# One hybrid block: adaptive norm, spatial gating and a gated linear recurrence

A Trainium2 kernel in Tile, and a series of changes to it. Each change is traced through the code, then its result is given.

The kernel runs one block over 1,024 prompt tokens and 8 sample tokens: an RMS norm with adaptive scale and shift, a spatial-gating branch, a gated linear recurrence after a convolution, a gated merge of both branches, and an output projection with residual and final norm. Most matrix operands are split into a rounded high part and a low remainder, so TensorE adds several passes into one fp32 PSUM bank, while ScalarE and VectorE evacuate, split and apply gates and GpSimd takes the powers, masks and some copies. Large tensors share 41 SBUF slots of 4,128 bytes, weights pass through rotating raw, hi and lo buffers, and every PSUM tile is one of eight banks under one tag. In the start-up phase the InOrder wrappers hold ScalarE, VectorE and TensorE to the order of the code. Data dependences, the issue_after edges, the order in which the code first writes tiles of one tag, and the release of a slot or bank after its last access, order much of the rest.

## The inputs

The reference program's inputs, by name, type and shape:

~~~text
x_prompt: float32 [1, 1024, 1024]
x_sample: float32 [8, 1, 1024]
c_prompt: float32 [1, 1024]
c_sample: float32 [8, 1024]
state_rglru_h: float32 [1, 8, 1024]
state_conv: float32 [1, 8, 3, 1024]
w_ada: float32 [1, 1024, 3072]
b_ada: float32 [1, 3072]
norm_g: float32 [1, 1024]
w_in: float32 [1, 1024, 7168]
v_norm_g: float32 [1, 1024]
w_s: float32 [1, 8, 128, 128]
b_s: float32 [1, 8, 128]
conv_w: float32 [1, 4, 1024]
conv_b: float32 [1, 1024]
w_rg_a: float32 [1, 16, 64, 64]
b_rg_a: float32 [1, 1024]
w_rg_x: float32 [1, 16, 64, 64]
b_rg_x: float32 [1, 1024]
lam: float32 [1, 1024]
w_pa: float32 [1, 1024, 1024]
w_pb: float32 [1, 1024, 1024]
w_out: float32 [1, 1024, 1024]
final_g: float32 [1024]
~~~

## The kernel

This version passes the check below.

~~~python
from contextlib import ExitStack
import concourse.bass as bass
import concourse.tile as tile
from concourse import mybir
from concourse.masks import make_identity
from concourse._compat import with_exitstack
F32 = mybir.dt.float32
F32R = mybir.dt.float32r
AF = mybir.ActivationFunctionType
ALU = mybir.AluOpType
P = 128
D = 1024
KT = D // P
NP = 1024
NS = 8
T = NP + NS
NT = NP // P
CH = T // 3
HD = 512
NF = 2
EPS = 1e-6
EVAC_PRIO = 400
C_RG = 8.0
NSLOT = 41
O_U, O_V, O_GA, O_XB, O_GB, O_ZA, O_ZB = (i * D for i in range(7))
V_SH, V_SC, V_NG, V_CB, V_BE, V_BO, V_LAM, V_CW, V_END = 0, 8, 16, 24, 32, 40, 48, 56, 88
class InOrder:
    def __init__(self, tc, eng, on):
        self.tc, self.eng, self.on = tc, eng, on
    def __getattr__(self, name):
        f = getattr(self.eng, name)
        def call(*args, **kwargs):
            ins = f(*args, **kwargs)
            if self.on[0]:
                self.last = self.tc.keep_in_program_order(ins).ins
            return ins
        return call
@with_exitstack
def tile_hybrid_step(
    ctx: ExitStack,
    tc: tile.TileContext,
    x_prompt: bass.AP,
    x_sample: bass.AP,
    c_prompt: bass.AP,
    c_sample: bass.AP,
    state_rglru_h: bass.AP,
    state_conv: bass.AP,
    w_ada: bass.AP,
    b_ada: bass.AP,
    norm_g: bass.AP,
    w_in: bass.AP,
    v_norm_g: bass.AP,
    w_s: bass.AP,
    b_s: bass.AP,
    conv_w: bass.AP,
    conv_b: bass.AP,
    w_rg_a: bass.AP,
    b_rg_a: bass.AP,
    w_rg_x: bass.AP,
    b_rg_x: bass.AP,
    lam: bass.AP,
    w_pa: bass.AP,
    w_pb: bass.AP,
    w_out: bass.AP,
    final_g: bass.AP,
    y_prompt: bass.AP,
    y_sample: bass.AP,
    h_prompt: bass.AP,
    conv_prompt: bass.AP,
    h_sample: bass.AP,
    conv_sample: bass.AP,
    chunk_v_sample: bass.AP,
):
    nc = tc.nc
    in_order = [False]
    V, A, TE = (InOrder(tc, e, in_order) for e in (nc.vector, nc.scalar, nc.tensor))
    G = nc.gpsimd
    const = ctx.enter_context(tc.tile_pool(name="const", bufs=1))
    slots = ctx.enter_context(tc.tile_pool(name="slots", bufs=NSLOT))
    wst = ctx.enter_context(tc.tile_pool(name="wst", bufs=2))
    sml = ctx.enter_context(tc.tile_pool(name="sml", bufs=2))
    psp = ctx.enter_context(tc.tile_pool(name="psp", bufs=8, space=bass.MemoryType.PSUM))
    drm = ctx.enter_context(tc.tile_pool(name="drm", bufs=1, space=bass.MemoryType.DRAM))
    win = w_in[0]
    wada = w_ada[0]
    def ctile(shape, name, dt=F32):
        return const.tile(shape, dt, tag=name, name=name)
    def slot(name, shape=None, dt=F32):
        t = slots.tile([P, T], dt, tag="s", name=name)
        if shape is None:
            return t[:, 0:T]
        n = 1
        for d in shape[1:]:
            n *= d
        v = t[:, 0:n]
        if len(shape) == 3:
            v = v.rearrange("p (a b) -> p a b", a=shape[1])
        elif len(shape) == 4:
            v = v.rearrange("p (a b c) -> p a b c", a=shape[1], b=shape[2])
        return v
    def bank(name):
        return psp.tile([P, HD], F32, tag="ps", name=name)
    def split(hi, lo, src):
        A.activation(hi, src, AF.Copy)
        V.tensor_tensor(lo, src, hi.bitcast(F32), ALU.subtract)
    last_w = [None]
    def load_raw(name, shape, parts):
        raw = wst.tile(shape, F32, tag="raw", name=f"raw_{name}", bufs=3)
        for dst, src in parts(raw):
            last_w[0] = nc.sync.dma_start(out=dst, in_=src).ins
        return raw
    def load_split(name, shape, parts):
        raw = load_raw(name, shape, parts)
        hi = wst.tile(shape, F32R, tag="hi", name=f"hi_{name}")
        lo = wst.tile(shape, F32R, tag="lo", name=f"lo_{name}")
        split(hi[:], lo[:], raw[:])
        return hi, lo
    def load_w(name, w2d, col):
        return load_split(
            name,
            [P, KT, P],
            lambda r: [(r[:], w2d[:, col : col + P].rearrange("(k p) n -> p k n", p=P))],
        )
    def product(name, w, xs):
        hi, lo = w
        for c in range(3):
            ps = bank(f"ps_{name}_{c}")
            sl = slice(c * CH, (c + 1) * CH)
            n = 0
            for k in range(KT):
                xh, xl = xs[k]
                for lhs, rhs in ((hi, xh), (hi, xl), (lo, xh)):
                    TE.matmul(
                        ps[:, :CH], lhs[:, k, :], rhs[:, sl], start=(n == 0), stop=(n == 3 * KT - 1)
                    )
                    n += 1
            yield ps[:, :CH], sl
    ident = ctile([P, P], "ident")
    make_identity(nc, ident)
    nhalf = ctile([P, 2], "nhalf")
    G.memset(nhalf, -0.5)
    wup = bank("wup")
    def warm(n):
        for _ in range(n):
            TE.matmul(wup[:, 0:P], ident, ident, start=True, stop=True)
    pre_act = ctile([P, 2], "pre_act")
    A.activation(pre_act, nhalf, AF.Silu)
    def inv_rms(name, ss, rows, n):
        ms = sml.tile([P, 8], F32, tag="ms", name=f"ms_{name}", bufs=4)
        rs = sml.tile([P, 8], F32, tag="rs", name=f"rs_{name}", bufs=4)
        V.tensor_scalar(ms[:rows, :n], ss, 1.0 / D, EPS, ALU.mult, ALU.add)
        G.tensor_tensor(
            rs[:rows, :n], ms[:rows, :n], nhalf[:rows, 0:1].broadcast_to([rows, n]), ALU.pow
        )
        return rs[:rows, :n]
    crow = sml.tile([72, P], F32, tag="rows", name="crow")
    nc.sync.dma_start(out=crow[0:64, :], in_=c_sample.rearrange("b (k p) -> (b k) p", p=P))
    nc.sync.dma_start(out=crow[64:72, :], in_=c_prompt.rearrange("b (k p) -> (b k) p", p=P))
    def ada_parts(kt, half):
        rows = wada[half * HD : (half + 1) * HD]
        return lambda r: [
            (
                r[:, :, j * P : (j + 1) * P],
                rows[:, j * D + kt * P : j * D + (kt + 1) * P].rearrange("(k p) n -> p k n", p=P),
            )
            for j in range(2)
        ]
    def ada_raw(kt):
        out = []
        for q in range(2):
            if kt < 8:
                raw = slot(f"raw_ada{kt}_{q}", [P, 4, 2 * P])
            else:
                raw = wst.tile([P, 4, 2 * P], F32, tag="raw", name=f"raw_ada{kt}_{q}", bufs=3)
            for dst, src in ada_parts(kt, q)(raw):
                last_w[0] = nc.sync.dma_start(out=dst, in_=src).ins
            out.append(raw)
        return out
    adas = {}
    def ada_hi(kt, q):
        hi = wst.tile([P, 4, 2 * P], F32R, tag="hi", name=f"hi_ada{kt}_{q}")
        A.activation(hi[:], adar[kt][q][:], AF.Copy)
        adas[kt, q] = [hi]
    def ada_lo(kt, q):
        lo = wst.tile([P, 4, 2 * P], F32R, tag="lo", name=f"lo_ada{kt}_{q}")
        V.tensor_tensor(lo[:], adar[kt][q][:], adas[kt, q][0][:].bitcast(F32), ALU.subtract)
        adas[kt, q].append(lo)
    def ada_split(kt, q):
        ada_hi(kt, q)
        ada_lo(kt, q)
    in_order[0] = True
    A.activation(crow, crow, AF.Silu)
    scp = ctile([P, KT, 42], "scp", F32R)
    scf = ctile([P, KT, 10], "scf")
    G.memset(scp[:].bitcast(F32), 0.0)
    psc = bank("psc")
    TE.transpose(psc[:, 0:72], crow, ident[0:72, 0:72])
    pscv = psc[:, 0:72].rearrange("p (b k) -> p k b", b=9)
    V.tensor_copy(scf[:, :, 0:9], pscv)
    A.activation(scp[:, :, 0:9], pscv, AF.Copy)
    V.tensor_tensor(scp[:, :, 32:41], pscv, scp[:, :, 0:9].bitcast(F32), ALU.subtract)
    warm(3)
    junk = ctile([P, D], "junk", mybir.dt.bfloat16)
    def x_src(tt):
        return x_prompt[0, tt * P : (tt + 1) * P, :] if tt < NT else x_sample[:, 0, :]
    xts = {}
    def x_load(tt):
        xt = xts[tt] = slot(f"x{tt}", [P, D])[0 : P if tt < NT else NS]
        last_w[0] = nc.sync.dma_start(out=xt, in_=x_src(tt)).ins
    xrs = {}
    def x_sq(tt):
        rows = P if tt < NT else NS
        ss = xrs[tt] = sml.tile([P, 1], F32, tag="ssx", name=f"ssx{tt}", bufs=4)[:rows]
        A.activation(junk[:rows], xts[tt], AF.Square, accum_out=ss)
    def x_ms(tt):
        xrs[tt] = inv_rms(f"x{tt}", xrs[tt], P if tt < NT else NS, 1)
    def x_rms(tt):
        x_sq(tt)
        x_ms(tt)
    def x_scale(tt, eng):
        eng.tensor_scalar(xts[tt], xts[tt], xrs[tt], None, ALU.mult)
    vec = ctile([P, V_END], "vec")
    def vec_load(eng, parts):
        a = parts[0][0]
        e = parts[-1][0] + parts[-1][1].shape[0] // P
        vrow = sml.tile([e - a, P], F32, tag="rows", name=f"vrow{a}")
        for off, src in parts:
            if isinstance(src, tuple):
                c0 = src[2]
                with tc.issue_after(last_w[0]):
                    for q in range(2):
                        eng.dma_start(
                            out=vrow[off - a : off - a + KT, 64 * q : 64 * q + 64],
                            in_=src[q].rearrange("(k p) -> k p", p=P)[:, c0 : c0 + 64],
                        )
                continue
            n = src.shape[0] // P
            if eng is not G:
                with tc.issue_after(last_w[0]):
                    eng.dma_start(
                        out=vrow[off - a : off - a + n, :], in_=src.rearrange("(k p) -> k p", p=P)
                    )
                continue
            eng.dma_start(
                out=vrow[off - a : off - a + n, :], in_=src.rearrange("(k p) -> k p", p=P)
            )
        return vrow, a, e
    def vec_fin(vrow, a, e):
        ps = bank(f"vec{a}")
        TE.transpose(ps[:, 0 : e - a], vrow, ident[0 : e - a, 0 : e - a])
        A.activation(vec[:, a:e], ps[:, 0 : e - a], AF.Copy)
    vl0 = vec_load(G, [(V_SH, b_ada[0, 0 : 2 * D]), (V_NG, norm_g[0])])
    adar = {0: ada_raw(0)}
    x_load(0)
    wvr = {}
    def wv_raw(kt):
        raw = wvr[kt] = wst.tile([P, 2, HD], F32, tag="raw", name=f"raw_wv{kt}", bufs=3)
        for half in range(2):
            c0 = O_V + half * HD
            last_w[0] = nc.sync.dma_start(
                out=raw[:, half], in_=win[kt * P : (kt + 1) * P, c0 : c0 + HD]
            ).ins
    wv_raw(0)
    x_load(1)
    adar[1] = ada_raw(1)
    wv_raw(1)
    x_load(2)
    adar[2] = ada_raw(2)
    sc1 = ctile([P, KT], "sc1")
    av = ctile([P, KT, 9], "av")
    sv = ctile([P, KT, 9], "sv")
    adaps = {}
    def ada_mm(kt, q):
        if q == 0:
            adaps[kt] = bank(f"ada{kt}")
        ps = adaps[kt]
        for k in range(4):
            for j, w in enumerate(adas[kt, q]):
                TE.matmul(
                    ps[0:41, 0 : 2 * P],
                    scp[:, 4 * q + k, 0:41],
                    w[:, k, :],
                    start=(q == 0 and k == 0 and j == 0),
                    stop=(q == 1 and k == 3 and j == 1),
                )
    def ada_full(kt, q):
        if q == 0:
            adaps[kt] = bank(f"ada{kt}")
        for k in range(4):
            TE.matmul(
                adaps[kt][0:9, 0 : 2 * P],
                scf[:, 4 * q + k, 0:9],
                adar[kt][q][:, k, :],
                start=(q == 0 and k == 0),
                stop=(q == 1 and k == 3),
            )
    ats = {}
    def ada_at(kt):
        ps = adaps[kt]
        at = ats[kt] = sml.tile([9, 2, P], F32, tag="at", name=f"at{kt}", bufs=1)
        atv = at[:].rearrange("p j n -> p (j n)")
        if kt < NF:
            A.activation(atv, ps[0:9, 0 : 2 * P], AF.Copy)
        else:
            A.activation(atv, ps[32:41, 0 : 2 * P], AF.Copy)
            V.tensor_tensor(atv, ps[0:9, 0 : 2 * P], atv, ALU.add)
    def ada_ss(kt):
        ps, at = adaps[kt], ats[kt]
        p2 = ps[:, 2 * P : HD]
        for j in range(2):
            TE.transpose(p2[:, 16 * j : 16 * j + 9], at[:, j, :], ident[0:9, 0:9])
        V.tensor_scalar(sv[:, kt, :], p2[:, 0:9], vec[:, V_SH + kt : V_SH + kt + 1], None, ALU.add)
        V.tensor_scalar(
            av[:, kt, :],
            p2[:, 16:25],
            sc1[:, kt : kt + 1],
            vec[:, V_NG + kt : V_NG + kt + 1],
            ALU.add,
            ALU.mult,
        )
    h = {}
    def make_ht(kt, t0, n):
        ps = bank(f"ht{kt}_{t0}")
        for j in range(n):
            TE.transpose(ps[:, j * P : (j + 1) * P], xts[t0 + j][:, kt * P : (kt + 1) * P], ident)
        return ps, kt, t0, n
    def put_h(ps, kt, t0, n, mid=None, *args):
        if kt not in h:
            h[kt] = slot(f"hh{kt}", dt=F32R), slot(f"hl{kt}", dt=F32R)
        hh, hl = h[kt]
        sl = slice(t0 * P, (t0 + n) * P)
        pv = ps[:, 0 : n * P]
        a8, s8 = av[:, kt, 8:9], sv[:, kt, 8:9]
        A.activation(hh[:, sl], pv, AF.Identity, bias=s8, scale=a8)
        hf = sml.tile([P, HD], F32, tag="hf", name=f"hf{kt}_{t0}", bufs=1)[:, 0 : n * P]
        V.tensor_scalar(hf, pv, a8, s8, ALU.mult, ALU.add)
        if mid:
            mid(*args)
        V.tensor_tensor(hl[:, sl], hf, hh[:, sl].bitcast(F32), ALU.subtract)
    def make_h(kt, t0, n):
        put_h(*make_ht(kt, t0, n))
    def make_hs():
        ps = bank("hts")
        for kt in range(KT):
            TE.transpose(
                ps[:, kt * NS : (kt + 1) * NS],
                xts[NT][:, kt * P : (kt + 1) * P],
                ident[0:NS, 0:NS],
            )
        pq = ps[:, 0 : KT * NS].rearrange("p (k b) -> p k b", k=KT)
        V.tensor_tensor(pq, pq, av[:, :, 0:8], ALU.mult)
        V.tensor_tensor(pq, pq, sv[:, :, 0:8], ALU.add)
        split(hsp[:, :, 0:8], hsp[:, :, 32:40], pq)
        for kt in range(KT):
            split(h[kt][0][:, NP:T], h[kt][1][:, NP:T], pq[:, kt])
    hsp = ctile([P, KT, 42], "hsp", F32R)
    G.memset(hsp[:].bitcast(F32), 0.0)
    wv = {}
    def wv_hi(kt, half):
        t = slot(f"wv{kt}_{half}", [P, 2, HD], F32R)
        wv[kt, half] = (t[:, 0], t[:, 1])
        return t[:, 0], wvr[kt][:, half]
    def wv_lo(kt, half):
        hi, lo = wv[kt, half]
        V.tensor_tensor(lo, wvr[kt][:, half], hi.bitcast(F32), ALU.subtract)
    def wv_split(kt, half):
        A.activation(*wv_hi(kt, half), AF.Copy)
        wv_lo(kt, half)
    def tok_mm(ps, xhl, whl, k, rows, c0, sl, passes=(0, 1, 2)):
        xh, xl = xhl
        wh, wl = whl
        for j in passes:
            a, b = ((xh, wh), (xh, wl), (xl, wh))[j]
            TE.matmul(
                ps[0:rows, 0 : sl.stop - sl.start],
                a[:, c0 : c0 + rows],
                b[:, sl],
                start=(k == 0 and j == 0),
                stop=(k == KT - 1 and j == 2),
            )
    def packed_mm(ps, pk, whl, k, sl):
        for j, b in enumerate(whl):
            TE.matmul(
                ps[0:41, :],
                pk[:, k, 0:41],
                b[:, sl],
                start=(k == 0 and j == 0),
                stop=(k == KT - 1 and j == 1),
            )
    def unpack(dst, ps, n):
        A.activation(dst, ps[32 : 32 + n, :], AF.Copy)
        V.tensor_tensor(dst, ps[0:n, :], dst, ALU.add)
    h0s = slice(0, HD)
    vps = {}
    def v_mm(kt, tts, half):
        for tt in tts:
            if (tt, half) not in vps:
                vps[tt, half] = bank(f"v{tt}_{half}")
        for j in range(3):
            for tt in tts:
                tok_mm(vps[tt, half], h[kt], wv[kt, half], kt, P, tt * P, h0s, (j,))
    ada_full(0, 0)
    vec_fin(*vl0)
    V.tensor_scalar(sc1, vec[:, V_SC : V_SC + KT], 1.0, None, ALU.add)
    ada_full(0, 1)
    x_rms(0)
    A.activation(*wv_hi(0, 0), AF.Copy)
    ada_at(0)
    x_scale(0, V)
    warm(3)
    ada_ss(0)
    wv_lo(0, 0)
    A.activation(*wv_hi(0, 1), AF.Copy)
    hts = make_ht(0, 0, 1)
    put_h(*hts)
    wv_lo(0, 1)
    x_rms(1)
    v_mm(0, (0,), 0)
    x_scale(1, V)
    v_mm(0, (0,), 1)
    ada_full(1, 0)
    make_h(0, 1, 1)
    ada_full(1, 1)
    wv_split(1, 0)
    wv_split(1, 1)
    ada_at(1)
    x_sq(2)
    v_mm(0, (1,), 0)
    ada_ss(1)
    x_ms(2)
    hts = make_ht(1, 0, 2)
    v_mm(0, (1,), 1)
    put_h(*hts)
    wv_raw(2)
    adar[3] = ada_raw(3)
    wv_raw(3)
    adar[4] = ada_raw(4)
    x_load(3)
    x_scale(2, V)
    ada_split(2, 0)
    v_mm(1, (0, 1), 0)
    ada_split(2, 1)
    hts = make_ht(0, 2, 1)
    v_mm(1, (0,), 1)
    put_h(*hts)
    hts = make_ht(1, 2, 1)
    v_mm(1, (1,), 1)
    put_h(*hts)
    ada_mm(2, 0)
    ada_mm(2, 1)
    v_mm(0, (2,), 0)
    ada_at(2)
    wv_split(2, 0)
    v_mm(0, (2,), 1)
    v_mm(1, (2,), 0)
    ada_ss(2)
    hts = make_ht(2, 0, 3)
    ada_split(3, 0)
    put_h(*hts)
    wv_split(2, 1)
    v_mm(1, (2,), 1)
    ada_split(3, 1)
    for kt in range(2, KT):
        nx = kt + 1 < KT
        if kt == 2:
            v_mm(kt, (0, 1, 2), 0)
        if nx:
            ada_mm(kt + 1, 0)
            ada_mm(kt + 1, 1)
            ada_at(kt + 1)
            if kt + 2 < KT:
                ada_split(kt + 2, 0)
                ada_hi(kt + 2, 1)
        if kt == 2:
            v_mm(kt, (0,), 1)
        else:
            v_mm(kt, (0, 1, 2), 0)
        if nx:
            ada_ss(kt + 1)
            hts = make_ht(kt + 1, 0, 3)
            if kt + 2 < KT:
                ada_lo(kt + 2, 1)
            put_h(*hts, wv_split, kt + 1, 0)
            wv_split(kt + 1, 1)
            if kt + 2 < KT:
                wv_raw(kt + 2)
            if kt + 3 < KT:
                adar[kt + 3] = ada_raw(kt + 3)
            if kt + 2 < 8:
                x_load(kt + 2)
        if kt < 7:
            x_rms(kt + 1)
            x_scale(kt + 1, G)
        else:
            for q in range(2):
                make_h(q, 3, 4)
        v_mm(kt, (1, 2) if kt == 2 else (0, 1, 2), 1)
    in_order[0] = False
    vl1 = vec_load(
        nc.sync,
        [
            (V_CB, conv_b[0]),
            (V_BE, (b_rg_a[0], b_rg_x[0], 0)),
            (V_BO, (b_rg_x[0], b_rg_a[0], 64)),
            (V_LAM, lam[0]),
            (V_CW, conv_w[0].rearrange("w d -> (w d)")),
        ],
    )
    vec_fin(*vl1)
    vg = {}
    ssv = ctile([P, NT, 2], "ssv")
    def v_evac(tt, half, ps):
        for j in range(4):
            g = half * 4 + j
            if g not in vg:
                vg[g] = slot(f"vg{g}", [P, NT, P])
            V.tensor_copy(vg[g][:, tt, :], ps[:, j * P : (j + 1) * P])
        A.activation(junk[:, 0:HD], ps, AF.Square, accum_out=ssv[:, tt, half : half + 1])
    vsr = slot("vsr", [P, D])[0:NS]
    def v_tile(tt, half):
        ps = bank(f"v{tt}_{half}")
        for k in range(KT):
            if tt < NT:
                tok_mm(ps, h[k], wv[k, half], k, P, tt * P, h0s)
            else:
                packed_mm(ps, hsp, wv[k, half], k, h0s)
        if tt < NT:
            v_evac(tt, half, ps)
        else:
            unpack(vsr[:, half * HD : (half + 1) * HD], ps, NS)
    for tt in range(3):
        v_evac(tt, 0, vps[tt, 0])
    for kt in range(KT):
        if 0 < kt < KT - 1:
            make_h(kt + 1, 3, 4)
        v_mm(kt, (3, 4, 5, 6), 0)
    for tt in range(3):
        v_evac(tt, 1, vps[tt, 1])
    for tt in range(3, 7):
        v_evac(tt, 0, vps[tt, 0])
    v_tile(3, 1)
    for kt in range(KT):
        make_h(kt, 7, 1)
    x_load(8)
    x_rms(8)
    x_scale(8, G)
    v_tile(4, 1)
    v_tile(7, 0)
    make_hs()
    v_tile(5, 1)
    v_tile(8, 0)
    v_tile(8, 1)
    vss = ctile([P, 1], "vss")
    A.activation(junk[:NS], vsr, AF.Square, accum_out=vss[:NS])
    rvs = inv_rms("vs", vss[:NS], NS, 1)
    vgb = slot("vgb", [P, D])[0:NS]
    with tc.issue_after(last_w[0]):
        nc.sync.dma_start(out=vgb, in_=v_norm_g[0].partition_broadcast(NS))
    V.scalar_tensor_tensor(vsr, vsr, rvs, vgb, ALU.mult, ALU.mult)
    nc.sync.dma_start(out=chunk_v_sample[0, :, 0, :], in_=vsr)
    wsr = slot("wsr", [P, KT, P])
    bsb = slot("bsb", [P, D])
    with tc.issue_after(last_w[0]):
        nc.sync.dma_start(out=wsr, in_=w_s[0].rearrange("g t s -> t g s"))
        nc.sync.dma_start(out=bsb, in_=b_s[0].rearrange("g t -> (g t)").partition_broadcast(P))
    vgr = sml.tile([KT, P], F32, tag="rows", name="vgr")
    with tc.issue_after(last_w[0]):
        nc.sync.dma_start(out=vgr, in_=v_norm_g[0].rearrange("(k p) -> k p", p=P))
    vst = ctile([P, KT, NS], "vst")
    vgc = ctile([P, KT], "vgc")
    w00 = ctile([P, KT], "w00")
    wsq = []
    def spatial_consts():
        ones1 = sml.tile([1, P], F32, tag="rows", name="ones1")
        G.memset(ones1, 1.0)
        G.affine_select(
            out=wsr,
            in_=wsr,
            pattern=[[0, KT], [-1, P]],
            compare_op=ALU.is_ge,
            fill=0.0,
            base=0,
            channel_multiplier=1,
        )
        pst = bank("pst")
        TE.matmul(pst[:, 80 : 80 + KT], ones1, wsr[0:1, :, 0], start=True, stop=True)
        for k in range(KT):
            TE.transpose(
                pst[:, k * NS : (k + 1) * NS], vsr[0:NS, k * P : (k + 1) * P], ident[0:NS, 0:NS]
            )
        TE.transpose(pst[:, 64 : 64 + KT], vgr, ident[0:KT, 0:KT])
        A.activation(w00, pst[:, 80 : 80 + KT], AF.Copy)
        A.activation(vst, pst[:, 0:64].rearrange("p (k b) -> p k b", k=KT), AF.Copy)
        A.activation(vgc, pst[:, 64 : 64 + KT], AF.Copy)
        for half in range(2):
            wsb = slot(f"wsb{half}", [P, 4, 2 * P], F32R).rearrange("p g (a t) -> p g a t", a=2)
            wsq.append(wsb)
            ps = bank(f"wst{half}")
            for j in range(4):
                TE.transpose(ps[:, j * P : (j + 1) * P], wsr[:, half * 4 + j, :], ident)
            split(wsb[:, :, 0, :], wsb[:, :, 1, :], ps[:, :].rearrange("p (g t) -> p g t", g=4))
    for tt in range(6, NT):
        v_tile(tt, 1)
        if tt == 6:
            spatial_consts()
    ssv1 = ctile([P, NT], "ssv1")
    V.tensor_tensor(ssv1, ssv[:, :, 0], ssv[:, :, 1], ALU.add)
    rsv = ctile([P, NT], "rsv")
    V.tensor_copy(rsv, inv_rms("v", ssv1[:], P, NT))
    vn = {}
    ya, yb, mg = [], [], []
    sas, sbs, xbs, scan_out = {}, {}, {}, {}
    t1s, conv_out = {}, {}
    mad = [drm.tile([P, T], F32, tag=f"mad{m}", name=f"mad{m}") for m in range(KT)]
    ofm = ctile([P, 20, KT], "ofm")
    def v_norm(g):
        vnh, vnl = slot(f"vnh{g}", [P, NT, P], F32R), slot(f"vnl{g}", [P, NT, P], F32R)
        V.tensor_tensor(
            vg[g][:],
            vg[g][:],
            rsv[:].rearrange("p (j o) -> p j o", o=1).broadcast_to([P, NT, P]),
            ALU.mult,
        )
        split(vnh[:], vnl[:], vg[g][:])
        vn[g] = (vnh, vnl)
    def do_ga(g, w):
        t1 = t1s[g] = slot(f"t1_{g}")
        for ps, sl in product(f"ga{g}", w, h):
            A.activation(t1[:, sl], ps, AF.Silu)
    def do_u(g, w):
        t1 = t1s[g]
        for ps, sl in product(f"u{g}", w, h):
            V.tensor_tensor(t1[:, sl], ps, t1[:, sl], ALU.mult)
    def do_sp(g, w):
        t1 = t1s[g]
        vnh, vnl = vn[g]
        t3 = slot(f"t3_{g}")
        wsb = wsq[g // 4][:, g % 4]
        wcat = wsb.rearrange("p a t -> p (a t)")
        for pr in range(4):
            ps = bank(f"sp{g}_{pr}")
            for j in range(2):
                n = pr * 2 + j
                c0 = j * 2 * P
                TE.matmul(ps[:, c0 : c0 + 2 * P], vnh[:, n, :], wcat, start=True, stop=False)
                TE.matmul(
                    ps[:, c0 + P : c0 + 2 * P], vnl[:, n, :], wsb[:, 0, :], start=False, stop=True
                )
            pv = ps[:, :].rearrange("p (j a t) -> p j a t", j=2, a=2)
            tv = t3[:, pr * 2 * P : (pr + 1) * 2 * P].rearrange("p (j t) -> p j t", j=2)
            bv = (
                bsb[:, g * P : (g + 1) * P]
                .rearrange("p (o t) -> p o t", o=1)
                .broadcast_to([P, 2, P])
            )
            V.scalar_tensor_tensor(tv, pv[:, :, 1, :], vgc[:, g : g + 1], bv, ALU.mult, ALU.add)
            V.scalar_tensor_tensor(tv, pv[:, :, 0, :], vgc[:, g : g + 1], tv, ALU.mult, ALU.add)
        V.scalar_tensor_tensor(
            t3[:, NP:T],
            vst[:, g, :],
            w00[:, g : g + 1],
            bsb[:, g * P : g * P + 1].broadcast_to([P, NS]),
            ALU.mult,
            ALU.add,
        )
        V.tensor_tensor(t3[:], t3[:], t1[:], ALU.mult)
        yh, yl = slot(f"yah{g}", dt=F32R), slot(f"yal{g}", dt=F32R)
        split(yh[:], yl[:], t3[:])
        ya.append((yh, yl))
        if g + 1 < KT:
            v_norm(g + 1)
    mark = {}
    def do_za(m, w):
        sa = sas[m] = slot(f"sa{m}")
        for ps, sl in product(f"za{m}", w, h):
            mark["act"] = A.activation(sa[:, sl], ps, AF.Sigmoid).ins
    def do_pa(m, w):
        sa = sas[m]
        for ps, sl in product(f"pa{m}", w, ya):
            V.tensor_tensor(sa[:, sl], ps, sa[:, sl], ALU.mult)
        nc.sync.dma_start(out=mad[m], in_=sa)
    def col(off, i):
        return vec[:, off + i : off + i + 1]
    crg = ctile([P, KT], "crg")
    ncrg = ctile([P, KT], "ncrg")
    pre = ctile([P, KT, NS], "pre")
    sth = ctile([P, 256], "sth")
    h0v = sth[:, 0:64].rearrange("p (b k) -> p k b", b=NS)
    bd = []
    def do_rgconsts(_, w):
        strow = sml.tile([64, P], F32, tag="rows", name="strow")
        srow = [sml.tile([96, P], F32, tag="rows", name=f"srow{j}") for j in range(2)]
        scv = state_conv[0].rearrange("b w (k p) -> (b w k) p", p=P)
        with tc.issue_after(last_w[0]):
            nc.sync.dma_start(
                out=strow, in_=state_rglru_h[0].rearrange("b (k p) -> (b k) p", p=P)
            )
            for j in range(2):
                nc.sync.dma_start(out=srow[j], in_=scv[j * 96 : (j + 1) * 96, :])
            nc.sync.dma_start(out=conv_sample[0, :, 0:2, :], in_=state_conv[0, :, 1:3, :])
        pss = bank("pss")
        TE.transpose(pss[:, 0:64], strow, ident[0:64, 0:64])
        for j in range(2):
            TE.transpose(pss[:, 64 + 96 * j : 160 + 96 * j], srow[j], ident[0:96, 0:96])
        A.activation(sth, pss[:, 0:256], AF.Copy)
        stv = sth[:, 64:256].rearrange("p (b w k) -> p w k b", b=NS, w=3)
        for i in range(KT):
            V.tensor_scalar(
                pre[:, i, :], stv[:, 0, i, :], col(V_CW, i), col(V_CB, i), ALU.mult, ALU.add
            )
            for k in (1, 2):
                V.scalar_tensor_tensor(
                    pre[:, i, :],
                    stv[:, k, i, :],
                    col(V_CW + 8 * k, i),
                    pre[:, i, :],
                    ALU.mult,
                    ALU.add,
                )
        lamv = vec[:, V_LAM : V_LAM + KT]
        le = ctile([P, KT], "le")
        with tc.issue_after(mark["act"]):
            A.activation(le, lamv, AF.Abs)
            A.activation(le, le, AF.Exp, scale=-1.0)
        l1 = ctile([P, KT], "l1")
        V.tensor_scalar(l1, le, 2.0, None, ALU.add)
        V.reciprocal(l1, l1)
        V.tensor_tensor(l1, l1, le, ALU.mult)
        l2 = ctile([P, KT], "l2")
        V.tensor_tensor(l2, l1, l1, ALU.mult)
        l3 = ctile([P, KT], "l3")
        V.tensor_scalar(l3, l2, 1.0 / 15, 1.0 / 13, ALU.mult, ALU.add)
        for n in (11, 9, 7, 5, 3, 1):
            V.tensor_tensor(l3, l3, l2, ALU.mult)
            V.tensor_scalar(l3, l3, 1.0 / n, None, ALU.add)
        V.tensor_tensor(l3, l3, l1, ALU.mult)
        V.tensor_scalar(l3, l3, 2.0, None, ALU.mult)
        V.tensor_scalar(l2, lamv, -1.0, 0.0, ALU.mult, ALU.max)
        V.tensor_tensor(l3, l3, l2, ALU.add)
        V.tensor_scalar(crg, l3, C_RG, None, ALU.mult)
        V.tensor_scalar(ncrg, l3, -C_RG, None, ALU.mult)
        for q in range(2):
            rgw = slot(f"rgw{q}", [P, 4, 4, 64])
            with tc.issue_after(last_w[0]):
                for wr, order in ((w_rg_a, (0, 3)), (w_rg_x, (1, 2))):
                    wv4 = wr[0, 8 * q : 8 * q + 8].rearrange("(i hh) p j -> hh p i j", hh=2)
                    for hd, c in enumerate(order):
                        for r in (0, 64):
                            nc.sync.dma_start(out=rgw[r : r + 64, :, c, :], in_=wv4[hd])
            bd.append(rgw)
        bdt = slot("bdt", [P, 4, 2 * P], F32R)
        bd.append([bdt[:, j, :].rearrange("p (g n) -> p g n", g=2) for j in range(4)])
    def do_xb(i, w):
        xx = slot(f"xb{i}", [P, NP + 3])
        G.memset(xx[:, 0:3], 0.0)
        for ps, sl in product(f"xb{i}", w, h):
            n = min(sl.stop, NP) - sl.start
            with tc.high_priority(offset=EVAC_PRIO):
                A.activation(xx[:, sl.start + 3 : sl.start + 3 + n], ps[:, 0:n], AF.Copy)
                if n < CH:
                    A.activation(ofm[:, 12:20, i], ps[:, n:CH], AF.Copy)
        xbs[i] = xx
    def do_conv(i, w):
        xx = xbs[i]
        xc = slot(f"xc{i}")
        V.tensor_scalar(xc[:, 0:NP], xx[:, 0:NP], col(V_CW, i), col(V_CB, i), ALU.mult, ALU.add)
        for k in (1, 2, 3):
            V.scalar_tensor_tensor(
                xc[:, 0:NP], xx[:, k : k + NP], col(V_CW + 8 * k, i), xc[:, 0:NP], ALU.mult, ALU.add
            )
        V.scalar_tensor_tensor(
            xc[:, NP:T], ofm[:, 12:20, i], col(V_CW + 24, i), pre[:, i, :], ALU.mult, ALU.add
        )
        V.tensor_copy(ofm[:, 1:4, i], xx[:, NP : NP + 3])
        xe, xo = slot(f"xe{i}", dt=F32R), slot(f"xo{i}", dt=F32R)
        for xt, r, q in ((xe, slice(0, 64), slice(64, P)), (xo, slice(64, P), slice(0, 64))):
            V.tensor_copy(xt[r], xc[r])
            V.tensor_tensor(xt[q], xc[r], xt[r].bitcast(F32), ALU.subtract)
        bh, bl = bd[2][i % 2], bd[2][2 + i % 2]
        raw = bd[i // 4][:, i % 4].rearrange("p (g a) j -> p g (a j)", g=2)
        split(bh, bl, raw)
        conv_out[i] = (xc, (xe, xo), bh, bl)
    gates = {}
    def gate(i, hd):
        xc, xs, bh, bl = conv_out[i]
        g = slot(f"gate{hd}_{i}")
        gates.setdefault(i, []).append(g)
        for c in range(3):
            ps = bank(f"rg{i}_{hd}_{c}")
            sl = slice(c * CH, (c + 1) * CH)
            TE.matmul(ps[:, :CH], bh[:, hd, :], xs[hd][:, sl], start=True, stop=False)
            TE.matmul(ps[:, :CH], bl[:, hd, :], xs[hd][:, sl], start=False, stop=True)
            A.activation(g[:, sl], ps[:, :CH], AF.Sigmoid, bias=col((V_BE, V_BO)[hd], i))
        if hd == 1:
            se, so = gates[i]
            r, ig = slot(f"r{i}"), slot(f"ig{i}")
            nc.sync.dma_start(out=ig[0:64], in_=se[64:P])
            nc.sync.dma_start(out=ig[64:P], in_=so[0:64])
            G.tensor_copy(r[0:64], se[0:64])
            G.tensor_copy(r[64:P], so[64:P])
            gates[i] = (r, ig)
    def do_chain(i, w):
        xc = conv_out[i][0]
        r, ig = gates[i]
        if i > 0:
            y_rnn(i - 1, mark["act"])
        V.tensor_tensor(ig[:], ig[:], xc[:], ALU.mult)
        th = slot(f"th{i}")
        A.activation(th, r, AF.Tanh, scale=crg[:, i : i + 1])
        ex = A.activation(r, r, AF.Exp, scale=ncrg[:, i : i + 1])
        sq = slot(f"sq{i}")
        A.activation(sq, r, AF.Square)
        V.scalar_tensor_tensor(th[:], sq[:], 1.0, th[:], ALU.add, ALU.mult)
        mark["act"] = A.activation(th, th, AF.Sqrt).ins
        V.tensor_tensor(ig[:], th[:], ig[:], ALU.mult)
        V.tensor_tensor_scan(th[:, 0:NP], r[:, 0:NP], ig[:, 0:NP], 0.0, ALU.mult, ALU.add)
        V.tensor_tensor(th[:, NP:T], r[:, NP:T], h0v[:, i, :], ALU.mult)
        V.tensor_tensor(th[:, NP:T], th[:, NP:T], ig[:, NP:T], ALU.add)
        V.tensor_copy(ofm[:, 0:1, i], th[:, NP - 1 : NP])
        V.tensor_copy(ofm[:, 4:12, i], th[:, NP:T])
        scan_out[i] = th
    def do_gb(i, w):
        gr = scan_out[i, "g"] = slot(f"gr{i}")
        for c, (ps, sl) in enumerate(product(f"gb{i}", w, h)):
            with tc.high_priority(offset=EVAC_PRIO):
                A.activation(gr[:, sl], ps, AF.Sigmoid)
                V.tensor_tensor(gr[:, sl], ps, gr[:, sl], ALU.mult)
            if c < 2:
                gate(i, c)
        if i + 1 < KT:
            do_conv(i + 1, None)
        do_chain(i, None)
        if i == KT - 1:
            y_rnn(i, mark["act"])
    def y_rnn(i, after):
        gr = scan_out[i, "g"]
        V.tensor_tensor(gr[:], gr[:], scan_out[i][:], ALU.mult)
        yh, yl = slot(f"ybh{i}", dt=F32R), slot(f"ybl{i}", dt=F32R)
        split(yh[:], yl[:], gr[:])
        yb.append((yh, yl))
    def do_zb(m, w):
        sb = sbs[m] = slot(f"sb{m}")
        for ps, sl in product(f"zb{m}", w, h):
            A.activation(sb[:, sl], ps, AF.Copy if m < 2 else AF.Sigmoid)
        if m == 1:
            with tc.issue_after(mark["act"]):
                for q in range(2):
                    A.activation(sbs[q], sbs[q], AF.Sigmoid)
    def do_states(_, w):
        pso = [bank(f"pso{j}") for j in range(2)]
        orow = [sml.tile([96, P], F32, tag="rows", name=f"orow{j}") for j in range(2)]
        ofv = ofm[:].rearrange("p q k -> p (q k)")
        for j, (a, n) in enumerate(((0, 96), (96, 64))):
            TE.transpose(pso[j][0:n, 0:P], ofv[:, a : a + n], ident)
            A.activation(orow[j][0:n, :], pso[j][0:n, 0:P], AF.Copy)
        for dst, a, n in (
            (h_prompt[0].rearrange("b (k p) -> (b k) p", p=P), 0, 8),
            (conv_prompt[0, 0].rearrange("w (k p) -> (w k) p", p=P), 8, 24),
            (h_sample[0].rearrange("b (k p) -> (b k) p", p=P), 32, 64),
        ):
            nc.sync.dma_start(out=dst, in_=orow[0][a : a + n, :])
        for b in range(NS):
            nc.sync.dma_start(
                out=conv_sample[0, b, 2].rearrange("(k p) -> k p", p=P),
                in_=orow[1][b * 8 : b * 8 + 8, :],
            )
    pg = []
    gts = {}
    def do_gate(k, w):
        if k == 0:
            pg.extend((bank("pg0"), bank("pg1")))
        for j, wj in enumerate(w):
            for half in range(2):
                TE.matmul(
                    pg[half][0:41, :],
                    scp[:, k, 0:41],
                    wj[:, half * HD : (half + 1) * HD],
                    start=(k == 0 and j == 0),
                    stop=(k == KT - 1 and j == 1),
                )
        if k == KT - 1:
            gsm = gts["s"] = slot("gsm", [P, D])[0:9]
            gbc = gts["p"] = slot("gbc", [P, D])
            grow = drm.tile([1, D], F32, tag="grow", name="grow")
            nc.sync.dma_start(out=gbc[0:9], in_=b_ada[0, 2 * D : 3 * D].partition_broadcast(9))
            for half in range(2):
                sl = slice(half * HD, (half + 1) * HD)
                unpack(gsm[:, sl], pg[half], 9)
            V.tensor_tensor(gsm, gsm, gbc[0:9], ALU.add)
            nc.sync.dma_start(out=grow, in_=gsm[8:9])
            nc.sync.dma_start(out=gbc, in_=grow[0].partition_broadcast(P))
    def do_pb(m, w):
        ma = slot(f"ma{m}")
        with tc.issue_after(last_w[0]):
            nc.sync.dma_start(out=ma, in_=mad[m])
        sb = sbs[m]
        mh, ml = slot(f"mgh{m}", dt=F32R), slot(f"mgl{m}", dt=F32R)
        for ps, sl in product(f"pb{m}", w, yb):
            V.tensor_tensor(sb[:, sl], ps, sb[:, sl], ALU.mult)
            V.tensor_tensor(sb[:, sl], sb[:, sl], ma[:, sl], ALU.add)
            split(mh[:, sl], ml[:, sl], sb[:, sl])
        split(hsp[:, m, 0:8], hsp[:, m, 32:40], sb[:, NP:T])
        mg.append((mh, ml))
    ops = []
    for g in range(KT):
        ops += [("ga", g), ("u", g), ("sp", g)]
    ops += [("za", 0), ("za", 1)]
    for m in range(KT - 1):
        ops.append(("pa", m))
        if m + 2 < KT:
            ops.append(("za", m + 2))
    ops += [("rgconsts", 0), ("xb", 0), ("conv", 0), ("pa", KT - 1), ("xb", 1)]
    for i in range(KT):
        ops += [("gb", i), ("xb", i + 2) if i + 2 < KT else ("zb", i + 2 - KT)]
    ops += [("zb", m) for m in range(2, KT)]
    ops.append(("states", 0))
    for m in range(KT):
        ops += [("gate", m), ("pb", m)]
    wsrc = {
        "ga": (win, O_GA), "u": (win, O_U), "za": (win, O_ZA), "xb": (win, O_XB),
        "gb": (win, O_GB), "zb": (win, O_ZB), "pa": (w_pa[0], 0), "pb": (w_pb[0], 0),
    }
    todo = [o for o in ops if o[0] in wsrc or o[0] == "gate"]
    ready = {}
    def fetch():
        if not todo:
            return
        kind, i = todo.pop(0)
        if kind == "gate":
            ready[kind, i] = load_split(
                f"gate{i}", [P, D], lambda r: [(r[:], wada[i * P : (i + 1) * P, 2 * D : 3 * D])]
            )
        else:
            w2d, off = wsrc[kind]
            ready[kind, i] = load_w(f"{kind}{i}", w2d, off + i * P)
    wo = {}
    def wo_load(k):
        raw = load_raw(f"wo{k}", [P, D], lambda r: [(r[:], w_out[0][k * P : (k + 1) * P, :])])
        hi, lo = slot(f"woh{k}", [P, D], F32R), slot(f"wol{k}", [P, D], F32R)
        split(hi[:], lo[:], raw[:])
        wo[k] = (hi, lo)
    acts = {
        "ga": do_ga, "u": do_u, "sp": do_sp, "za": do_za, "pa": do_pa, "rgconsts": do_rgconsts,
        "xb": do_xb, "conv": do_conv, "gb": do_gb, "zb": do_zb, "states": do_states, "pb": do_pb,
        "gate": do_gate,
    }
    with tc.issue_after(V.last), tc.issue_after(A.last):
        fetch()
    for kind, i in ops:
        if (kind, i) in ready:
            fetch()
        if (kind, i) == ("ga", 0):
            v_norm(0)
        if (kind, i) == ("pb", KT - 1):
            for k in range(2):
                wo_load(k)
        acts[kind](i, ready.pop((kind, i), None))
    gbc, gsm = gts["p"], gts["s"]
    for k in range(2, KT):
        wo_load(k)
    fgb = slot("fgb", [P, D])
    with tc.issue_after(last_w[0]):
        nc.sync.dma_start(out=fgb, in_=final_g.partition_broadcast(P))
    def y_dst(tt):
        return y_prompt[0, tt * P : (tt + 1) * P, :] if tt < NT else y_sample[:, 0, :]
    def halves(step):
        return [slice(c, c + step) for c in range(0, D, step)]
    xr, ssq = {}, {}
    def residual(tt, ps, sl, n):
        rows = P if tt < NT else NS
        if tt not in xr:
            xr[tt] = slot(f"xr{tt}", [P, D])[0:rows]
            with tc.issue_after(last_w[0]):
                nc.sync.dma_start(out=xr[tt], in_=x_src(tt))
            ssq[tt] = sml.tile([P, 4], F32, tag="sso", name=f"sso{tt}", bufs=4)
        if tt < NT:
            V.tensor_tensor(ps, ps, gbc[:, sl], ALU.mult)
            V.tensor_tensor(xr[tt][:, sl], ps, xr[tt][:, sl], ALU.add)
        else:
            tmp = slot(f"os_{sl.start}", [P, HD])[0:NS]
            unpack(tmp, ps, NS)
            V.tensor_tensor(tmp, tmp, gsm[0:NS, sl], ALU.mult)
            V.tensor_tensor(xr[tt][:, sl], tmp, xr[tt][:, sl], ALU.add)
        A.activation(
            junk[0:rows, sl], xr[tt][:, sl], AF.Square, accum_out=ssq[tt][0:rows, n : n + 1]
        )
        V.tensor_tensor(xr[tt][:, sl], xr[tt][:, sl], fgb[0:rows, sl], ALU.mult)
    def finish(tt, n):
        rows = P if tt < NT else NS
        ss = ssq[tt]
        for j in range(1, n):
            V.tensor_tensor(ss[0:rows, 0:1], ss[0:rows, 0:1], ss[0:rows, j : j + 1], ALU.add)
        rs = inv_rms(f"o{tt}", ss[0:rows, 0:1], rows, 1)
        V.tensor_scalar(xr[tt][:, 0:HD], xr[tt][:, 0:HD], rs, None, ALU.mult)
        A.activation(xr[tt][:, HD:D], xr[tt][:, HD:D], AF.Copy, scale=rs)
        for sl in halves(HD):
            nc.sync.dma_start(out=y_dst(tt)[:, sl], in_=xr[tt][:, sl])
    first = [(tt, half) for tt in range(4) for half in range(2)]
    po = {q: bank(f"o{q[0]}_{q[1]}") for q in first}
    hs = halves(HD)
    for k in range(2):
        for tt, half in first:
            tok_mm(po[tt, half], mg[k], wo[k], k, P, tt * P, hs[half])
    for tt, half in first:
        for k in range(2, KT):
            tok_mm(po[tt, half], mg[k], wo[k], k, P, tt * P, hs[half])
        residual(tt, po[tt, half], hs[half], half)
        if half == 1:
            finish(tt, 2)
    for tt in (8, 4, 5, 6, 7):
        parts = hs if tt != 7 else [slice(0, HD), slice(HD, HD + 256), slice(HD + 256, D)]
        for n, sl in enumerate(parts):
            ps = bank(f"o{tt}_{n}")
            for k in range(KT):
                if tt < NT:
                    tok_mm(ps, mg[k], wo[k], k, P, tt * P, sl)
                else:
                    packed_mm(ps, hsp, wo[k], k, sl)
            residual(tt, ps if tt == NT else ps[:, 0 : sl.stop - sl.start], sl, n)
        finish(tt, len(parts))
_INS = [
    "x_prompt", "x_sample", "c_prompt", "c_sample", "state_rglru_h", "state_conv",
    "w_ada", "b_ada", "norm_g", "w_in", "v_norm_g", "w_s", "b_s", "conv_w", "conv_b",
    "w_rg_a", "b_rg_a", "w_rg_x", "b_rg_x", "lam", "w_pa", "w_pb", "w_out", "final_g",
]
_OUTS = [
    (1, 1024, 1024), (8, 1, 1024), (1, 1, 1024), (1, 1, 3, 1024),
    (1, 8, 1024), (1, 8, 3, 1024), (1, 8, 1, 1024),
]
def kernel(**inputs):
    import numpy as np
    import concourse.bacc as bacc
    from concourse.bass_utils import run_bass_kernel_spmd
    nc = bacc.Bacc("TRN2", target_bir_lowering=False, num_devices=1)
    arrays, args = {}, []
    for name in _INS:
        a = np.ascontiguousarray(inputs[name])
        arrays[f"in_{name}_dram"] = a
        args.append(
            nc.dram_tensor(
                f"in_{name}_dram", a.shape, mybir.dt.from_np(a.dtype), kind="ExternalInput"
            ).ap()
        )
    for i, shape in enumerate(_OUTS):
        args.append(nc.dram_tensor(f"out_{i}_dram", shape, F32, kind="ExternalOutput").ap())
    with tile.TileContext(nc) as tc:
        tile_hybrid_step(tc, *args)
    r = run_bass_kernel_spmd(nc, [arrays], core_ids=[0])
    return tuple(r.results[0][f"out_{i}_dram"] for i in range(len(_OUTS)))
~~~

## The check

Each version is built for the chip and then run in the instruction-level simulator with its race detector on. The run must end, and the outputs must be finite and agree with the reference within bounds. A version can fail by a data race (a PSUM bank conflict among them), a semaphore race, a deadlock, NaN or inf, wrong values, a read of memory that it has not written, or a refusal by the build. The simulator fills memory that was never written with NaN and refuses most reads of bytes that still belong to an earlier tile. Tile gives a tile its slot at its first write; tiles of one tag take their slots in the order in which the code first writes them, while other ready work may be reordered; a deadlock over slots is found when the kernel is built.

## Change 1, to the kernel above

~~~diff
--- before.py
+++ after.py
@@ -332,11 +332,10 @@
         pv = ps[:, 0 : n * P]
         a8, s8 = av[:, kt, 8:9], sv[:, kt, 8:9]
         A.activation(hh[:, sl], pv, AF.Identity, bias=s8, scale=a8)
-        hf = sml.tile([P, HD], F32, tag="hf", name=f"hf{kt}_{t0}", bufs=1)[:, 0 : n * P]
-        V.tensor_scalar(hf, pv, a8, s8, ALU.mult, ALU.add)
+        V.tensor_scalar(pv, pv, a8, s8, ALU.mult, ALU.add)
         if mid:
             mid(*args)
-        V.tensor_tensor(hl[:, sl], hf, hh[:, sl].bitcast(F32), ALU.subtract)
+        V.tensor_tensor(hl[:, sl], pv, hh[:, sl].bitcast(F32), ALU.subtract)
     def make_h(kt, t0, n):
         put_h(*make_ht(kt, t0, n))
     def make_hs():
~~~

put_h drops the hf staging tile and forms the scaled value in place in the PSUM view pv, which the subtraction into hl then reads. Two things are to be checked: whether A.activation has read the transposed values from pv before V.tensor_scalar overwrites them, and whether eight psp banks suffice when each ht bank stays held through mid and the subtraction.

`A.activation(hh[:, sl], pv, AF.Identity, bias=s8, scale=a8)` reads pv, and the next line, `V.tensor_scalar(pv, pv, a8, s8, ALU.mult, ALU.add)`, writes the same bytes. The framework records this write-after-read on the bank and makes VectorE wait for ScalarE, so hh comes from the untouched transposes. The Trainium skill's PSUM page lets VectorE write 4-byte elements to PSUM and take one PSUM input. The output is F32, and the subtraction pairs pv with hh in SBUF.

In the kt loop six vps banks are open, for tiles 0 to 2 in two halves; adaps[kt + 1] is the seventh and ht the eighth. `mid` is `wv_split`, which takes no bank. The next bank takers, `ada_mm(kt + 2, 0)` where kt + 2 is below KT and then the next `make_ht`, stand after the subtraction in the code. They reuse the banks freed by `ada_ss(kt + 1)` and by that subtraction, so each wait points backwards. Later, three half-1 banks and v3_0 to v6_0 make seven, leaving the eighth for ht. Every request is met.

Verdict: it passes the check.

Result: the version passed the check.

## Change 2, to the kernel above

~~~diff
--- before.py
+++ after.py
@@ -297,7 +297,7 @@
     ats = {}
     def ada_at(kt):
         ps = adaps[kt]
-        at = ats[kt] = sml.tile([9, 2, P], F32, tag="at", name=f"at{kt}", bufs=1)
+        at = ats[kt] = sml.tile([9, 2, P], F32, tag="at", name=f"at{kt}")
         atv = at[:].rearrange("p j n -> p (j n)")
         if kt < NF:
             A.activation(atv, ps[0:9, 0 : 2 * P], AF.Copy)
~~~

ada_at no longer passes bufs=1 for its at tile, so tag at takes the sml pool's default of two buffers. Two things are to be checked: whether the SBUF left beside slots, wst, const and the other sml tags holds a second at buffer, and whether ada_ss(kt) still reads the at tile that ada_at(kt) wrote.

One at tile is 2 × 128 × 4 = 1,024 bytes per partition. The slots take 41 × 4,128 = 169,248 bytes, and wst holds three raw, two hi and two lo buffers of 4,096 bytes, 28,672 in all. With every tile rounded up to 32 bytes, const comes to 9,184. The sml pool holds ms, rs, ssx and sso at 128 each, rows at 1,024, hf at 2,048 and two at buffers at 2,048, together 5,632. The sum is 212,736. The Trainium skill's SBUF page gives about 208 KiB usable, 212,992 bytes, so the second buffer fits.

`ats[kt]` stores the tile that `ada_at(kt)` writes, and `ada_ss(kt)` takes it back by the same key. ScalarE fills it, VectorE adds rows 0 to 8 of the bank in place when kt is at least 2, and the two transposes read it after those writes. The tile of kt + 2 gets its buffer only after the transposes of kt, which stand earlier in TensorE's kept order. Each transpose therefore reads the values of its own kt.

Verdict: it passes the check.

Result: the version passed the check.

## Change 3, to the kernel above

~~~diff
--- before.py
+++ after.py
@@ -31,9 +31,7 @@
         f = getattr(self.eng, name)
         def call(*args, **kwargs):
             ins = f(*args, **kwargs)
-            if self.on[0]:
-                self.last = self.tc.keep_in_program_order(ins).ins
-            return ins
+            return self.tc.keep_in_program_order(ins) if self.on[0] else ins
         return call
 @with_exitstack
 def tile_hybrid_step(
@@ -544,10 +542,14 @@
     x_load(8)
     x_rms(8)
     x_scale(8, G)
+    for tt in range(3, 7):
+        v_evac(tt, 0, vps[tt, 0])
+    for tt in range(3):
+        v_evac(tt, 1, vps[tt, 1])
+    v_tile(7, 0)
+    v_tile(3, 1)
+    make_hs()
     v_tile(4, 1)
-    v_tile(7, 0)
-    make_hs()
-    v_tile(5, 1)
     v_tile(8, 0)
     v_tile(8, 1)
     vss = ctile([P, 1], "vss")
@@ -573,6 +575,16 @@
     def spatial_consts():
         ones1 = sml.tile([1, P], F32, tag="rows", name="ones1")
         G.memset(ones1, 1.0)
+        pst = bank("pst")
+        TE.matmul(pst[:, 80 : 80 + KT], ones1, wsr[0:1, :, 0], start=True, stop=True)
+        for k in range(KT):
+            TE.transpose(
+                pst[:, k * NS : (k + 1) * NS], vsr[0:NS, k * P : (k + 1) * P], ident[0:NS, 0:NS]
+            )
+        TE.transpose(pst[:, 64 : 64 + KT], vgr, ident[0:KT, 0:KT])
+        A.activation(w00, pst[:, 80 : 80 + KT], AF.Copy)
+        A.activation(vst, pst[:, 0:64].rearrange("p (k b) -> p k b", k=KT), AF.Copy)
+        A.activation(vgc, pst[:, 64 : 64 + KT], AF.Copy)
         G.affine_select(
             out=wsr,
             in_=wsr,
@@ -582,16 +594,6 @@
             base=0,
             channel_multiplier=1,
         )
-        pst = bank("pst")
-        TE.matmul(pst[:, 80 : 80 + KT], ones1, wsr[0:1, :, 0], start=True, stop=True)
-        for k in range(KT):
-            TE.transpose(
-                pst[:, k * NS : (k + 1) * NS], vsr[0:NS, k * P : (k + 1) * P], ident[0:NS, 0:NS]
-            )
-        TE.transpose(pst[:, 64 : 64 + KT], vgr, ident[0:KT, 0:KT])
-        A.activation(w00, pst[:, 80 : 80 + KT], AF.Copy)
-        A.activation(vst, pst[:, 0:64].rearrange("p (k b) -> p k b", k=KT), AF.Copy)
-        A.activation(vgc, pst[:, 64 : 64 + KT], AF.Copy)
         for half in range(2):
             wsb = slot(f"wsb{half}", [P, 4, 2 * P], F32R).rearrange("p g (a t) -> p g a t", a=2)
             wsq.append(wsb)
@@ -599,9 +601,9 @@
             for j in range(4):
                 TE.transpose(ps[:, j * P : (j + 1) * P], wsr[:, half * 4 + j, :], ident)
             split(wsb[:, :, 0, :], wsb[:, :, 1, :], ps[:, :].rearrange("p (g t) -> p g t", g=4))
-    for tt in range(6, NT):
+    for tt in range(5, NT):
         v_tile(tt, 1)
-        if tt == 6:
+        if tt == 5:
             spatial_consts()
     ssv1 = ctile([P, NT], "ssv1")
     V.tensor_tensor(ssv1, ssv[:, :, 0], ssv[:, :, 1], ALU.add)
@@ -944,8 +946,7 @@
         "xb": do_xb, "conv": do_conv, "gb": do_gb, "zb": do_zb, "states": do_states, "pb": do_pb,
         "gate": do_gate,
     }
-    with tc.issue_after(V.last), tc.issue_after(A.last):
-        fetch()
+    fetch()
     for kind, i in ops:
         if (kind, i) in ready:
             fetch()
~~~

The change removes InOrder.last and the first fetch's issue_after guards, adds second evacuations of seven vps banks and a second v_tile(3, 1), moves v_tile(5, 1) into the last loop, and builds pst before affine_select. Two things are to be checked: whether the vps banks survive until their second v_evac with psp able to progress, and whether w00 is right when read from unmasked wsr.

Banks v0_1, v1_1, v2_1 and v3_0 to v6_0 are each read by two `v_evac` calls. A bank is released only after all its accessors, so seven stay held until the second reads. The eighth serves ht2_3 to ht7_3, the first v3_1 and ht0_7 to ht7_7 in turn; their consumers need no other bank. The second `v_evac` copies the same sums into the same vg columns and rewrites the same ssv entry, then frees the seven for `v_tile(7, 0)` and what follows. Half 1 is written for tiles 0 to 2, 3, 4 and, by `range(5, NT)`, 5 to 7; half 0 for 0 to 2, 3 to 6 and 7. All 16 ssv entries exist.

The pst matmul reads `wsr[0:1, :, 0]`, partition 0 and column 0. `affine_select` keeps elements where partition minus column is at least 0, and 0 − 0 passes, so masking leaves those values unchanged; its write waits for the matmul's read. The dropped `issue_after` lines only held the first fetch's split behind the last kept ScalarE and VectorE instructions, and no remaining line reads `V.last` or `A.last`. w00 is right.

Verdict: it passes the check.

Result: the version passed the check.

## Change 4, on top of change 3

~~~diff
--- before.py
+++ after.py
@@ -295,7 +295,7 @@
     ats = {}
     def ada_at(kt):
         ps = adaps[kt]
-        at = ats[kt] = sml.tile([9, 2, P], F32, tag="at", name=f"at{kt}", bufs=1)
+        at = ats[kt] = sml.tile([9, 2, P], F32, tag="at", name=f"at{kt}")
         atv = at[:].rearrange("p j n -> p (j n)")
         if kt < NF:
             A.activation(atv, ps[0:9, 0 : 2 * P], AF.Copy)
@@ -330,11 +330,10 @@
         pv = ps[:, 0 : n * P]
         a8, s8 = av[:, kt, 8:9], sv[:, kt, 8:9]
         A.activation(hh[:, sl], pv, AF.Identity, bias=s8, scale=a8)
-        hf = sml.tile([P, HD], F32, tag="hf", name=f"hf{kt}_{t0}", bufs=1)[:, 0 : n * P]
-        V.tensor_scalar(hf, pv, a8, s8, ALU.mult, ALU.add)
+        V.tensor_scalar(pv, pv, a8, s8, ALU.mult, ALU.add)
         if mid:
             mid(*args)
-        V.tensor_tensor(hl[:, sl], hf, hh[:, sl].bitcast(F32), ALU.subtract)
+        V.tensor_tensor(hl[:, sl], pv, hh[:, sl].bitcast(F32), ALU.subtract)
     def make_h(kt, t0, n):
         put_h(*make_ht(kt, t0, n))
     def make_hs():
@@ -532,12 +531,6 @@
         if 0 < kt < KT - 1:
             make_h(kt + 1, 3, 4)
         v_mm(kt, (3, 4, 5, 6), 0)
-    for tt in range(3):
-        v_evac(tt, 1, vps[tt, 1])
-    for tt in range(3, 7):
-        v_evac(tt, 0, vps[tt, 0])
-    v_tile(3, 1)
-    for kt in range(KT):
         make_h(kt, 7, 1)
     x_load(8)
     x_rms(8)
~~~

The change gives at the default buffer count, replaces hf by in-place arithmetic on pv, deletes the earlier evacuations and first v_tile(3, 1), and moves make_h(kt, 7, 1) into the v_mm loop. Two things are to be checked: whether make_h always obtains a psp bank while seven vps banks are open, and whether the SBUF pools fit with two at buffers and no hf.

After tiles 0 to 2 are evacuated for half 0, the open banks are v0_1, v1_1, v2_1 and v3_0 to v6_0, seven of eight. Every `make_h` in the loop uses the eighth: transposes fill it, ScalarE reads it into hh, VectorE rewrites pv and then subtracts hh. The write waits for ScalarE's read, and the subtraction has one PSUM input. None of these steps needs a further bank, so each ht bank is freed for the next. The single remaining `v_evac` of each of these seven banks comes after the loop. Tiles 0 to 7 are still evacuated in both halves, since `v_tile(3, 1)`, `v_tile(4, 1)` and `range(5, NT)` complete half 1.

Removing hf gives back 512 × 4 = 2,048 bytes per partition in sml, and a second at buffer costs 2 × 128 × 4 = 1,024. The pool is 1,024 bytes smaller than in the version it starts from, and slots, wst and const are the same size. `ats[kt]` keeps the tile by kt, so `ada_ss(kt)` reads its own. SBUF fits. x8 is now first written before vg4 to vg7; the last transposes of x3 to x7, all in the v_mm loop, free the five slots that these tiles need.

Verdict: it passes the check.

Result: the version passed the check.

## Change 5, on top of change 3

~~~diff
--- before.py
+++ after.py
@@ -394,9 +394,7 @@
         for tt in tts:
             if (tt, half) not in vps:
                 vps[tt, half] = bank(f"v{tt}_{half}")
-        for j in range(3):
-            for tt in tts:
-                tok_mm(vps[tt, half], h[kt], wv[kt, half], kt, P, tt * P, h0s, (j,))
+            tok_mm(vps[tt, half], h[kt], wv[kt, half], kt, P, tt * P, h0s)
     ada_full(0, 0)
     vec_fin(*vl0)
     V.tensor_scalar(sc1, vec[:, V_SC : V_SC + KT], 1.0, None, ALU.add)
@@ -417,18 +415,17 @@
     x_scale(1, V)
     v_mm(0, (0,), 1)
     ada_full(1, 0)
+    ada_full(1, 1)
     make_h(0, 1, 1)
-    ada_full(1, 1)
+    ada_at(1)
     wv_split(1, 0)
-    wv_split(1, 1)
-    ada_at(1)
-    x_sq(2)
+    x_rms(2)
     v_mm(0, (1,), 0)
     ada_ss(1)
-    x_ms(2)
     hts = make_ht(1, 0, 2)
     v_mm(0, (1,), 1)
     put_h(*hts)
+    wv_split(1, 1)
     wv_raw(2)
     adar[3] = ada_raw(3)
     wv_raw(3)
@@ -532,12 +529,6 @@
         if 0 < kt < KT - 1:
             make_h(kt + 1, 3, 4)
         v_mm(kt, (3, 4, 5, 6), 0)
-    for tt in range(3):
-        v_evac(tt, 1, vps[tt, 1])
-    for tt in range(3, 7):
-        v_evac(tt, 0, vps[tt, 0])
-    v_tile(3, 1)
-    for kt in range(KT):
         make_h(kt, 7, 1)
     x_load(8)
     x_rms(8)
~~~

The change runs each tile's three passes together in v_mm, reorders the start-up around ada_full(1, 1) and wv_split(1, 1), deletes the earlier evacuations and first v_tile(3, 1), and moves make_h(kt, 7, 1) into the loop. Two things are to be checked: whether wv[1, 1] is written before any v_mm reads it, and whether make_h can obtain a bank beside seven open vps banks.

`wv_split(1, 1)` now stands after the put_h of `make_ht(1, 0, 2)`. The first reader of wv[1, 1] is `v_mm(1, (0,), 1)`, which comes after `v_mm(1, (0, 1), 0)` and so after the split. The raw tag has three buffers: raw_wv2 takes the third, raw_wv3 takes that of raw_wv0, and raw_wv1 stays until its split has read it. `ada_full(1, 1)` closes the ada1 group before `ada_at(1)` copies it. In v_mm each tile has its own bank, and `start=(k == 0 and j == 0)` still opens each group on its first pass, so running three passes per tile adds the same terms.

Beside the seven banks v0_1 to v2_1 and v3_0 to v6_0, one bank remains. Each `make_h` fills it with transposes, and ScalarE and VectorE read it into hh and hf. hf is freed by the subtraction into hl, and no step asks for another bank. The `make_h(kt, 7, 1)` calls find x7 scaled at kt = 6 of the earlier loop and h[kt] created. Each obtains the bank in turn. x8 is now first written before vg4 to vg7; the last transposes of x3 to x7, all in this loop, free the five slots that these tiles need.

Verdict: it passes the check.

Result: the version passed the check.

## Change 6, to the kernel above

~~~diff
--- before.py
+++ after.py
@@ -544,10 +544,14 @@
     x_load(8)
     x_rms(8)
     x_scale(8, G)
+    for tt in range(3, 7):
+        v_evac(tt, 0, vps[tt, 0])
+    for tt in range(3):
+        v_evac(tt, 1, vps[tt, 1])
+    v_tile(7, 0)
+    v_tile(3, 1)
+    make_hs()
     v_tile(4, 1)
-    v_tile(7, 0)
-    make_hs()
-    v_tile(5, 1)
     v_tile(8, 0)
     v_tile(8, 1)
     vss = ctile([P, 1], "vss")
~~~

The change adds a second evacuation of seven vps banks and a second v_tile(3, 1), places v_tile(7, 0) and make_hs among them, and removes the v_tile(5, 1) call there. Two things are to be checked: whether the vps banks keep their sums until the second v_evac without stalling psp, and whether every token tile's vg and ssv entries are written in both halves before v_norm and ssv1 read them.

The seven banks v0_1, v1_1, v2_1 and v3_0 to v6_0 now have a second reader, so each is released only after its second `v_evac`. Meanwhile the eighth bank serves the first v3_1 and then ht0_7 to ht7_7, one after another, and none of those needs another bank. No matmul writes the seven in between. The second copies put the same values in the same vg columns, the banks are freed, and `v_tile(7, 0)` proceeds. This place holds.

Half 1 is evacuated for tiles 0 to 2 from vps, for tile 3 twice, for tile 4 by `v_tile(4, 1)`, and for tiles 6 and 7 by `for tt in range(6, NT):`. The removed `v_tile(5, 1)` was the only half-1 call for tile 5; vps holds only its half 0. Thus `ssv[:, 5, 1]`, one of 16 entries per partition, is never written, and `V.tensor_tensor(ssv1, ssv[:, :, 0], ssv[:, :, 1], ALU.add)` reads it. Column 5 of vg4 to vg7 is missing too, but `v_norm` needs rsv, computed from ssv1, so ssv is met first.

Verdict: it reads memory that it has not written, or goes out of bounds.

Result: the version read memory that it had not written, or went out of bounds.

~~~text
RuntimeError: Attempt to read data for sbuf tensor ssv_802 (id: 153) accessed memory that's partially uninitialized
~~~

## Change 7, on top of change 3

~~~diff
--- before.py
+++ after.py
@@ -429,33 +429,33 @@
     hts = make_ht(1, 0, 2)
     v_mm(0, (1,), 1)
     put_h(*hts)
+    wv_split(1, 1)
     wv_raw(2)
     adar[3] = ada_raw(3)
     wv_raw(3)
     adar[4] = ada_raw(4)
     x_load(3)
+    warm(0)
+    ada_split(2, 0)
     x_scale(2, V)
-    ada_split(2, 0)
     v_mm(1, (0, 1), 0)
     ada_split(2, 1)
+    ada_mm(2, 0)
     hts = make_ht(0, 2, 1)
-    v_mm(1, (0,), 1)
+    v_mm(1, (0, 1), 1)
     put_h(*hts)
-    hts = make_ht(1, 2, 1)
-    v_mm(1, (1,), 1)
-    put_h(*hts)
-    ada_mm(2, 0)
     ada_mm(2, 1)
+    make_h(1, 2, 1)
+    ada_at(2)
     v_mm(0, (2,), 0)
-    ada_at(2)
     wv_split(2, 0)
     v_mm(0, (2,), 1)
-    v_mm(1, (2,), 0)
     ada_ss(2)
     hts = make_ht(2, 0, 3)
-    ada_split(3, 0)
     put_h(*hts)
     wv_split(2, 1)
+    v_mm(1, (2,), 0)
+    ada_split(3, 0)
     v_mm(1, (2,), 1)
     ada_split(3, 1)
     for kt in range(2, KT):
@@ -464,6 +464,8 @@
             v_mm(kt, (0, 1, 2), 0)
         if nx:
             ada_mm(kt + 1, 0)
+            if kt + 2 < KT:
+                ada_split(kt + 2, 0)
             ada_mm(kt + 1, 1)
             ada_at(kt + 1)
             if kt + 2 < KT:
@@ -532,12 +534,6 @@
         if 0 < kt < KT - 1:
             make_h(kt + 1, 3, 4)
         v_mm(kt, (3, 4, 5, 6), 0)
-    for tt in range(3):
-        v_evac(tt, 1, vps[tt, 1])
-    for tt in range(3, 7):
-        v_evac(tt, 0, vps[tt, 0])
-    v_tile(3, 1)
-    for kt in range(KT):
         make_h(kt, 7, 1)
     x_load(8)
     x_rms(8)
~~~

The change reorders the start-up, adds a second wv_split(1, 1) and an ada_split(kt + 2, 0) between the two ada_mm calls, deletes the earlier evacuations, and moves make_h(kt, 7, 1) into the loop. Two things are to be checked: whether the two-buffer hi and lo tags can serve the repeated ada_split in program order, and whether make_h can obtain a bank beside seven open vps banks.

At `ada_mm(kt + 1, 0)` the two hi buffers hold (kt + 1, 0) and (kt + 1, 1). The added `ada_split(kt + 2, 0)` takes the buffer that this call has just finished reading. After `ada_mm(kt + 1, 1)` both buffers come free for the second split and `ada_hi(kt + 2, 1)`, because the first pair's only reader is its own subtraction. The lo tag moves the same way. Every wait is on an earlier line, and `adas[kt, q] = [hi]` rebinds the pair, so ada_mm still sees exactly two operands. The second `wv_split(1, 1)` likewise rebinds wv[1, 1] before `v_mm(1, (0, 1), 1)`, from raw_wv1, which is still held. `warm(0)` issues nothing.

In the later loop v0_1, v1_1, v2_1 and v3_0 to v6_0 hold seven banks. Each ht tile takes the eighth, is read into hh and hf, and is released without a further bank. x7 was scaled at kt = 6, so `make_h(kt, 7, 1)` has its input, and the next call finds the bank free. x8 is now first written before vg4 to vg7; the last transposes of x3 to x7, all in this loop, free the five slots that these tiles need.

Verdict: it passes the check.

Result: the version passed the check.

## Change 8, on top of change 3

~~~diff
--- before.py
+++ after.py
@@ -532,12 +532,6 @@
         if 0 < kt < KT - 1:
             make_h(kt + 1, 3, 4)
         v_mm(kt, (3, 4, 5, 6), 0)
-    for tt in range(3):
-        v_evac(tt, 1, vps[tt, 1])
-    for tt in range(3, 7):
-        v_evac(tt, 0, vps[tt, 0])
-    v_tile(3, 1)
-    for kt in range(KT):
         make_h(kt, 7, 1)
     x_load(8)
     x_rms(8)
~~~

The change deletes the earlier evacuations of seven vps banks and the first v_tile(3, 1), and moves make_h(kt, 7, 1) into the loop that runs v_mm over tiles 3 to 6. Two things are to be checked: whether make_h can obtain a psp bank while seven vps banks are open, and whether x8 and vg4 to vg7 can obtain slots in their new first-write order.

In the loop the open banks are v0_1, v1_1, v2_1 and v3_0 to v6_0, seven of eight. `make_h(kt + 1, 3, 4)` and `make_h(kt, 7, 1)` use the eighth in turn. Each is read by one activation and one `tensor_scalar` into hf, whose buffer the subtraction frees; no step needs a second bank. The transposes read x7, scaled at kt = 6 of the in-order loop. The `v_evac` calls after `x_scale(8, G)` then free the seven, and `v_tile(3, 1)`, `v_tile(4, 1)` and `range(5, NT)` complete half 1.

After the half-0 evacuations of tiles 0 to 2, 16 h tiles, 16 wv tiles and vg0 to vg3 hold 36 slots, and x3 to x7 make 41. x8 is now first written before vg4 to vg7. `make_ht(7, 3, 4)` is the last reader of x3 to x6 and frees four slots: x8 takes one and vg4 to vg6 three. vg7 takes that of x7, freed by the transpose in `make_h(7, 7, 1)`. That uses all 41, and vsr follows once `make_hs` has read x8. No release waits for a later line.

Verdict: it passes the check.

Result: the version passed the check.
